# A change to a kernel

A Trainium2 kernel in raw Bass. Each change is traced through the code before it is run; then its result is given, and at the end why.

## The inputs

From the reference program:

~~~python
D_MODEL = 1024
BATCH = 1
SEQ = 2048
DEPTH = 1
D_MIX = D_MODEL
D_LRU = D_MIX // 2
D_HY = D_MIX - D_LRU
LRU_HEADS = 8
LRU_HEAD_DIM = D_LRU // LRU_HEADS
LRU_CONV = 4
LRU_C = 8.0
HY_ORDER = 2
HY_CONV = 3
HY_BANDS = 16
HY_EMB = 2 * HY_BANDS + 1
HY_FFN = 64
HY_FAST_DECAY_PCT = 0.3
HY_SLOW_DECAY_PCT = 1.5
HY_DECAY_TARGET = 1e-2
D_IN = 2 * D_LRU + (HY_ORDER + 1) * D_HY
N_GROUPS = 4
EXPERTS_PER_GROUP = 8
N_EXPERTS = N_GROUPS * EXPERTS_PER_GROUP
TOP_K = 2
D_EXPERT = D_MODEL // 2
MOE_BLOCK = 128
EPS = 1e-6
kernel_name = "hybrid_lru_hyena_hmoe_encoder"
~~~

The reference program's inputs, by name, type and shape:

~~~text
x: float32 [1, 2048, 1024]
norm_mix_g: float32 [1, 1024]
w_in: float32 [1, 1024, 2560]
lru_conv_w: float32 [1, 4, 512]
lru_conv_b: float32 [1, 512]
lru_wr_f: float32 [1, 8, 64, 64]
lru_br_f: float32 [1, 512]
lru_wi_f: float32 [1, 8, 64, 64]
lru_bi_f: float32 [1, 512]
lru_lambda_f: float32 [1, 512]
lru_wr_b: float32 [1, 8, 64, 64]
lru_br_b: float32 [1, 512]
lru_wi_b: float32 [1, 8, 64, 64]
lru_bi_b: float32 [1, 512]
lru_lambda_b: float32 [1, 512]
hy_conv_w: float32 [1, 3, 1536]
hy_conv_b: float32 [1, 1536]
hy_filt_w1: float32 [1, 33, 64]
hy_filt_b1: float32 [1, 64]
hy_filt_freq1: float32 [1, 64]
hy_filt_w2: float32 [1, 64, 64]
hy_filt_b2: float32 [1, 64]
hy_filt_freq2: float32 [1, 64]
hy_filt_w3: float32 [1, 64, 2048]
hy_skip: float32 [1, 2, 512]
grp_norm_lru_g: float32 [1, 512]
grp_norm_hy_g: float32 [1, 512]
w_out: float32 [1, 1024, 1024]
norm_ffn_g: float32 [1, 1024]
router_group_w: float32 [1, 1024, 4]
router_group_b: float32 [1, 4]
router_expert_w: float32 [1, 1024, 32]
router_expert_b: float32 [1, 32]
exp_w1: float32 [1, 32, 1024, 512]
exp_w3: float32 [1, 32, 1024, 512]
exp_w2: float32 [1, 32, 512, 1024]
norm_final_g: float32 [1024]
~~~

## The kernel

This version passes the check below. Parts that the changes do not touch are left out, as marked.

~~~python
import math
from contextlib import ExitStack
import numpy as np
import concourse.bass as bass
from concourse import mybir
from concourse.bass import ds
P = 128
SEQ, D = 2048, 1024
CH = 512
KC = D // P
CT = CH // P
NCHUNK = SEQ // 512
EPS = 1e-6
N = 2 * SEQ
R = 64
N1, N2 = P, N // P
HALF = N1 // 2
PAIRS = N2 // 2
NT = 16
N_GROUPS, PER_GROUP = 4, 8
N_EXP = N_GROUPS * PER_GROUP
D_EXP = 512
N_BLOCKS = SEQ * 2 // P + N_EXP
LEAD = 2
N_SLOTS = (LEAD + N_BLOCKS) * P
IDX_COLS = LEAD + N_BLOCKS + 2
F32, F16, I32 = mybir.dt.float32, mybir.dt.float16, mybir.dt.int32
# ... lines 28 to 31 left out
    def __init__(self, eng, sem, base=0):
        self.eng, self.sem, self.base, self.n = eng, sem, base, 0
# ... lines 34 to 37 left out
BASE = 16
# ... lines 39 to 55 left out
def in_place(nc, ctx, name, shape):
    offset = -(-nc.sbuf_base // 32) * 32
    low = ctx.enter_context(nc.sbuf_tensor(f"{name}_lo", shape, F32R))
    return low, nc.alloc_sbuf_tensor_at(f"{name}_raw", shape, F32, offset=offset)
def norm_and_filters(nc, dram, h_hi, h_lo, X, invn, ident, kst_out, marks):
    GROUPS = 4
# ... lines 62 to 65 left out
    with ExitStack() as ctx:
        sb = lambda name, shape, dt=F32: ctx.enter_context(nc.sbuf_tensor(name, shape, dt))
        sem = PhaseSemaphores(nc, ctx)
        feats_in, vec_in, w2_in, gain_in, ident_in, f_in = (sem(n, 0) for n in ("feats_in", "vec_in", "w2_in", "gain_in", "ident_in", "f_in"))
        x_in, dec_in = [sem(f"x_in{g}", 0) for g in range(GROUPS)], [sem(f"dec_in{s}", 0) for s in range(4)]
# ... lines 71 to 84 left out
        gain = sb("gain", [P, D])
# ... lines 86 to 97 left out
        pair = lambda name: ctx.enter_context(nc.psum_tensor(name, [P, 2, CH], F32))
        pk, pa = [pair("fk0"), pair("fk1")], [pair("fp0"), pair("fp1")]
        flat = [pk[n // 2][:, n % 2, :] for n in range(4)]
        junk = pa[1].rearrange("p a n -> p (a n)")
        per = NT // GROUPS
        FIRST = 6
        order = [*range(1, N2), 0]
# ... lines 105 to 157 left out
        def _(pe):
# ... lines 159 to 177 left out
            def generate(j):
                if j >= 2:
                    pe.wait_ge(k_ready, j - 1)
                for o in range(2):
                    for h in range(2):
                        rows, out = slice(R * h, R * h + R), slice(R * (h ^ o), R * (h ^ o) + R)
# ... lines 184 to 216 left out
        def _(act):
            for g in range(GROUPS):
                act.dma_start(X[:, g * per:(g + 1) * per, :], x_t[:, g * per:(g + 1) * per, :]).then_inc(x_in[g], 16)
            def square(first, last):
                for i in range(first, last):
                    if i % per == 0:
                        act.wait_ge(x_in[i // per], 16)
                    if i:
                        act.wait_ge(squares, i)
                    act.activation(junk, X[:, i, :], ACT.Square, accum_out=ssq[:, i:i + 1]).then_inc(squares, 1)
            def root(n):
# ... lines 228 to 330 left out
Q_CONV_W, Q_CONV_B, Q_BR, Q_BI, Q_LAM = 0, 4, (5, 7), (6, 8), (9, 10)
Q_HW, Q_HB, Q_GA, N_Q = 11, 20, 23, 25
Q_EXP = (25, 26)
def project_and_lru(nc, dram, h_hi, h_lo, invn, ident, ps, kst_out, marks):
    with ExitStack() as ctx:
        sb = lambda name, shape, dt=F32: ctx.enter_context(nc.sbuf_tensor(name, shape, dt))
        sem = PhaseSemaphores(nc, ctx)
# ... lines 338 to 341 left out
        exp_ready, tanh_ready, sqrt_ready, scanned, y_ready, y_out = (
# ... lines 343 to 358 left out
        I, Q = [spread_out.rearrange("p b l g n -> p (b l g n)"), hc[:, 1, :]], tst.rearrange("p t n -> p (t n)")
# ... lines 360 to 378 left out
        after = lambda f, n=3: 4 * f + n + 1
# ... lines 380 to 387 left out
        marks.update(weighed=weighed, xraw=xraw, WG=WG, fs=fs, mm_done=mm_done, evac=evac, tr_evac=tr_evac, xc_ready=xc_ready, sa_out=sa_out,
                     gates_done=after(gate_place[CT - 1] + 3), projected=after(place["g", CT - 1]),
                     last_chunk=lambda n: after(place["g", CT - 1], n))
        block = yield
        @block.sync
        def _(sp):
# ... lines 394 to 401 left out
            def store_y(c):
                sp.wait_ge(y_ready, c + 1)
                sp.dma_start(dram["YT"][:, :, c, :].rearrange("t p n -> p t n"), Q.rearrange("p (t n) -> p t n", n=P)).then_inc(y_out, 16)
            rows = [("lru_conv_w", Q_CONV_W), ("lru_conv_b", Q_CONV_B), ("lru_br_f", 5), ("lru_bi_f", 6),
# ... lines 406 to 449 left out
        def _(pe):
            def project(j):
                f, s = place[TILES[j]], j % 2
                pe.wait_ge(w_low, j + 1)
                for n in range(NCHUNK):
                    at_least(pe, evac, after(f - 1, n))
                    out = pj[n].rearrange("p (t q) -> p t q", q=P)
                    for k in range(KC):
                        cols = slice(k * P, k * P + P)
                        hi, lo = h_hi[:, 4 * n:4 * n + 4, cols], h_lo[:, 4 * n:4 * n + 4, cols]
# ... lines 460 to 475 left out
            def gate_quarters(c):
                pe.wait_ge(xc_ready, c + 1)
                pe.wait_ge(wg_in, 16 * 8 * (c + 1))
                for kind in range(2):
                    for n in range(NCHUNK):
# ... lines 481 to 483 left out
                        for d in range(2):
                            for h in range(2):
                                rows, out = halves[h], halves[h ^ d]
# ... lines 487 to 631 left out
        def _(dve):
# ... lines 633 to 676 left out
            def gate_result(c):
                by_row = lambda a: a.rearrange("p (n q) -> p n q", n=HALF)
                for n in range(NCHUNK):
                    rows = slice(n * HALF // NCHUNK, (n + 1) * HALF // NCHUNK)
# ... lines 681 to 743 left out
def conv(nc, dram, h_at, ps, kst_out, marks):
    with ExitStack() as ctx:
        sb = lambda name, shape, dt=F32: ctx.enter_context(nc.sbuf_tensor(name, shape, dt))
        sem = PhaseSemaphores(nc, ctx)
# ... lines 748 to 758 left out
        at = lambda name, shape, offset, dt=F32: nc.alloc_sbuf_tensor_at(name, shape, dt, offset=offset)
# ... lines 760 to 858 left out
        def _(pe):
# ... lines 860 to 883 left out
            def inverse(n):
# ... lines 885 to 936 left out
        def _(act):
# ... lines 938 to 948 left out
            def high(k):
                if k % 2 == 0:
                    act.wait_ge(wo_in[k // 2], 16)
                act.activation(w_hi[:, k, :], w_raw[:, k, :], ACT.Copy, scale=gAB[:, k // 4, k % 4:k % 4 + 1]).then_inc(w_high, 1)
# ... lines 953 to 962 left out
            for l in range(NT):
# ... lines 964 to 967 left out
                act.activation(spread_out[:, c % 3, l % 2 * 2, :], (pz, *pk)[l % 3][:, 0, :], ACT.Copy).then_inc(a_act, 1)
# ... lines 969 to 982 left out
        def _(dve):
# ... lines 984 to 1000 left out
            def low(k):
                dve.wait_ge(w_high, k + 1)
                dve.scalar_tensor_tensor(out=w_lo[:, k, :], in0=w_raw[:, k, :], scalar=gAB[:, k // 4, k % 4:k % 4 + 1], in1=w_hi[:, k, :].bitcast(F32),
                                         op0=ALU.mult, op1=ALU.subtract).then_inc(w_low, 1)
# ... lines 1005 to 1038 left out
    B, Inv = np.zeros((HALF, 2, N2, 2, N2)), np.zeros((HALF, 2, N2, 2, N2))
# ... lines 1040 to 1072 left out
def output_projection(nc, dram, ident, marks):
    NL = N_GROUPS + N_EXP
    with ExitStack() as ctx:
        sb = lambda name, shape, dt=F32: ctx.enter_context(nc.sbuf_tensor(name, shape, dt))
        sem = PhaseSemaphores(nc, ctx)
        stage_in, gate_in = [sem(f"stage5_in{s}", 0) for s in range(3)], [sem(f"gate5_in{s}", 0) for s in range(2)]
        y_in, x_in = [sem(f"y_in{s}", 0) for s in range(4)], [sem(f"x5_in{s}", 0) for s in range(2)]
# ... lines 1080 to 1089 left out
        LG, tables, next_phase = yield sem
# ... lines 1091 to 1093 left out
        X2 = sb("X2", [P, 4, D])
        rw, both = sb("rw", [P, KC, R]), sb("both", [P, NL])
        rb = sb("rb", [P, NL])
        gain = sb("gain_ffn", [P, D])
# ... lines 1098 to 1104 left out
        junk = sb("junk5", [P, D])
        st = sb("st5", [P, 2, 12])
        bank = lambda name: ctx.enter_context(nc.psum_tensor(name, [P, 512], F32))
# ... lines 1108 to 1115 left out
        def at_least(eng, s, count):
            if count > 0:
                eng.wait_ge(s, count)
        @block.sync
        def _(sp):
# ... lines 1121 to 1130 left out
            def load_x(t):
                at_least(sp, x2_ready, 2 * t - 2)
                for g in range(2):
                    sp.dma_start(xt[HALF * g:HALF * g + HALF, t % 2, :], x_t[t, g]).then_inc(x_in[t % 2], 16)
# ... lines 1135 to 1165 left out
            sp.wait_ge(table_in, 16 * len(tables))
        @block.gpsimd
        def _(pool):
            def order_quarters(t):
                pool.wait_ge(h_ready, t + 1)
                at_least(pool, h_out, 16 * t)
                pool.tensor_copy(h_quarters[:, :, :, :], h[:, t % 2, :].rearrange("p (q a k) -> p q k a", q=4, k=KC)).then_inc(quartered, 1)
# ... lines 1173 to 1185 left out
        def _(pe):
            def collect(t):
                pe.wait_ge(stage_in[t // 2 % 3], 16 * (t // 6) + 16)
                at_least(pe, zb_split, t)
                for g in range(2):
                    rows = slice(g * HALF, g * HALF + HALF)
# ... lines 1192 to 1212 left out
            def logits(n, tiles=slice(0, 2)):
# ... lines 1214 to 1217 left out
                for k in range(KC):
                    rows = slice(k % 2 * R, k % 2 * R + R)
# ... lines 1220 to 1266 left out
        def _(act):
            def first_half(t):
# ... lines 1269 to 1271 left out
                act.activation(sq[:, s, :], yt[:, t % 4, :], ACT.Square).then_inc(sq_ready, 1)
                at_least(act, projB, 2 * t - 2)
                act.activation(y_hi[:, s, 0, :], yt[:, t % 4, :], ACT.Copy).then_inc(ya_round, 1)
            def second_half(t):
# ... lines 1276 to 1280 left out
                act.activation(junk[:, 0:CH], z[:, s, :], ACT.Square, accum_out=st[:, s, 8:9]).then_inc(z_squared, 1)
                act.wait_ge(z_turned, t + 1)
                act.activation(y_hi[:, s, 1, :], pz[:, :], ACT.Copy).then_inc(zb_round, 1)
            def turned(t):
                for b in range(2):
                    act.wait_ge(tr, 2 * t + b + 1)
                    at_least(act, lg_mm, t // 2)
                    act.activation(hT[:, 4 * b:4 * b + 4, t % 2, :], by_k(pt[b]), ACT.Copy).then_inc(hT_ready, 1)
                act.wait_ge(quartered, t + 1)
                act.dma_start(dram["H2"][t * P:t * P + P, :], h_quarters.rearrange("p q k a -> p (q k a)")).then_inc(h_out, 16)
            def copy_logits(n):
                act.wait_ge(lg_mm, n + 1 + n // (NT // 2 - 1))
                at_least(act, folded, n)
                act.activation(lgS[:, :], lgT, ACT.Copy).then_inc(lg_copied, 1)
            first_half(0)
            second_half(0)
            for t in range(NT):
                s, q = t % 2, t % 4
                act.wait_ge(ms_inv, t + 1)
                act.activation(st[:, s, 4:6], st[:, s, 2:4], ACT.Sqrt).then_inc(rms_ready, 1)
# ... lines 1301 to 1308 left out
                act.dma_start(dram["X2"][t], X2[:, q, :]).then_inc(x2_out[q], 16)
                at_least(act, s2_ready, t)
                act.wait_ge(z_squared, min(t + 2, NT))
                act.activation(junk[:, :], X2[:, q, :], ACT.Square, accum_out=st[:, s, 9:10]).then_inc(s2_ready, 1)
                act.wait_ge(ms2_inv, t + 1)
                act.activation(st[:, s, 7:8], st[:, s, 6:7], ACT.Sqrt).then_inc(rs2, 1)
# ... lines 1315 to 1320 left out
        def _(dve):
            def add_bias(n):
                dve.wait_ge(folded, n + 1)
                dve.tensor_tensor(LG[:, 2 * n:2 * n + 2, :], pl, rb[:, :].unsqueeze(1).broadcast_to([P, 2, NL]), ALU.add).then_inc(lg_ready, 1)
# ... lines 1325 to 1331 left out
            def split_a(t):
# ... lines 1333 to 1335 left out
                dve.tensor_tensor(y_lo[:, s, 0, :], yt[:, t % 4, :], y_hi[:, s, 0, :].bitcast(F32), ALU.subtract).then_inc(ya_split, 1)
            def split_b(t):
                s = t % 2
                dve.wait_ge(zb_round, t + 1)
                dve.tensor_tensor(y_lo[:, s, 1, :], pz[:, :], y_hi[:, s, 1, :].bitcast(F32), ALU.subtract).then_inc(zb_split, 1)
# ... lines 1341 to 1343 left out
            for t in range(NT):
# ... lines 1345 to 1349 left out
                dve.tensor_scalar(st[:, s, 0:1], psq[:, 0:1], 1.0 / CH, EPS, ALU.mult, ALU.add).then_inc(ms, 1)
                dve.wait_ge(ms, t + 1)
                dve.reciprocal(st[:, s, 2:4], st[:, s, 0:2]).then_inc(ms_inv, 1)
# ... lines 1353 to 1355 left out
                dve.wait_ge(x_in[s], 32 * (t // 2) + 32)
# ... lines 1357 to 1377 left out
                dve.tensor_scalar(st[:, s, 10:11], st[:, s, 9:10], 1.0 / D, EPS, ALU.mult, ALU.add).then_inc(ms2, 1)
                dve.wait_ge(ms2, t + 1)
                dve.reciprocal(st[:, s, 6:7], st[:, s, 10:11]).then_inc(ms2_inv, 1)
# ... lines 1381 to 1385 left out
                dve.scalar_tensor_tensor(out=h[:, s, :], in0=X2[:, q, :], scalar=st[:, s, 7:8],
                                         in1=gain[:, :], op0=ALU.mult, op1=ALU.mult).then_inc(h_ready, 1)
            add_bias(NT // 2 - 1)
        yield
def route(nc, marks):
    NL = N_GROUPS + N_EXP
    FAR = 99.0
    with ExitStack() as ctx:
        sem = PhaseSemaphores(nc, ctx)
        steps, e_ready, exp_done, M_ready, counted = (sem(n) for n in ("r_steps", "e_ready", "exp_done", "M_ready", "counted"))
        place_ready, idx_mm, hit = sem("place_ready"), sem("idx_mm"), sem("hit")
        row_ready, col_ready, weight_mm = sem("row_ready"), sem("col_ready"), sem("weight_mm")
# ... lines 1398 to 1404 stand in the diff
            cursor[where] = offset + math.prod(shape[1:]) * (2 if dt == F16 else 4)
            return nc.alloc_sbuf_tensor_at(name, shape, dt, offset=offset)
        tri, ones, pos8, thr, tok, line, again, pad, quarter = (tables[n] for n in ("tri", "ones", "pos8", "thr", "tok", "line", "again", "pad", "quarter"))
        hit16, row16, col16 = (put("wy", n, [P, 2, NT, width], F16) for n, width in (("hit16", IDX_COLS), ("row16", P), ("col16", IDX_COLS)))
        row, col = put("wy", "row", [P, 2, NT, P], F32R), put("wy", "col", [P, 2, NT, 2, IDX_COLS], F32R)
        gates, g_hi, g_lo, slots = put("wy", "gates", [P, 2, NT]), put("wy", "g_hi", [P, 2, NT], F32R), put("wy", "g_lo", [P, 2, NT], F32R), put("wy", "slots", [P, 2, NT], I32)
        sb = lambda name, shape, dt=F32: put("xg", name, shape, dt)
        blank, token, pick = sb("blank", [P, IDX_COLS]), sb("token", [P, IDX_COLS], F16), sb("pick", [P, 4, 4, P // 4], F16)
# ... lines 1413 to 1418 left out
        M = [sb(f"M{i}", [P, NT, N_GROUPS, PER_GROUP]) for i in range(2)]
        Ms, tri16, ones16 = sb("Ms", [P, N_EXP, NT], F16), sb("tri16", [P, P], F16), sb("ones16", [P, P], F16)
        base, total = sb("base", [P, N_EXP * NT]), sb("total", [P, N_EXP])
        over = sb("over", [P, N_EXP, NT - 1])
        nb, cum = sb("nb", [P, N_EXP]), sb("cum", [P, N_EXP])
# ... lines 1424 to 1429 stand in the diff
        block = yield
        @block.gpsimd
        def _(pool):
            by_quarter = ident[:, :].rearrange("p (j b) -> p j b", j=4)
# ... lines 1434 to 1462 left out
        def _(act):
            act.activation(tri16[:, :], tri[:, :], ACT.Copy).then_inc(tables_ready, 1)
            act.activation(ones16[:, :], ones[:, :], ACT.Copy).then_inc(tables_ready, 1)
# ... lines 1466 to 1469 left out
            for c in range(2):
                act.wait_ge(hit, BASE + 2 * c + 2)
                act.activation(row[:, c, :, :], row16[:, c, :, :], ACT.Copy).then_inc(row_ready, 1)
        @block.vector
        def _(dve):
# ... lines 1475 to 1487 left out
            dve.tensor_tensor(e4[:, :, :], lg, over_last(m4[:, :], 4), ALU.subtract).then_inc(e_ready, 1)
# ... lines 1489 to 1493 left out
            dve.tensor_tensor(ex[:, :], m2[:, :], m1[:, :], ALU.subtract).then_inc(e_ready, 1)
# ... lines 1495 to 1529 left out
            for c in range(2):
                dve.tensor_tensor(hit16[:, c, :, :], across(line[:, 0:IDX_COLS], IDX_COLS), over_last(place[:, 0, c, :], IDX_COLS), ALU.is_equal).then_inc(hit, 1)
                dve.tensor_tensor(row16[:, c, :, :], across(line[:, :], P), over_last(place[:, 1, c, :], P), ALU.is_equal).then_inc(hit, 1)
                dve.wait_ge(hit, BASE + 2 * c + 2)
                dve.tensor_tensor(col16[:, c, :, :], hit16[:, c, :, :], over_last(tok[:, :], IDX_COLS), ALU.mult).then_inc(place_ready, 1)
            step(dve.tensor_copy(g_hi[:, :, :], gates[:, :, :]))
            step(dve.tensor_tensor(g_lo[:, :, :], gates[:, :, :], g_hi[:, :, :].bitcast(F32), ALU.subtract))
            def weigh(c, parts=(0, 1)):
                for part in parts:
                    g = (g_hi, g_lo)[part]
                    dve.tensor_tensor(col[:, c, :, part, :], hit16[:, c, :, :], over_last(g[:, c, :].bitcast(F32), IDX_COLS), ALU.mult).then_inc(col_ready, 1)
            weigh(0, (0,))
            dve.wait_ge(idx_mm, BASE + 1)
            dve.tensor_scalar(token[:, :], pr[:, 0:IDX_COLS], 1.0, 1.0, ALU.max, ALU.subtract).then_inc(token_ready, 1)
            step(dve.tensor_scalar(blank[:, :], pr[:, 0:IDX_COLS], 0.0, pad[:, 0:1], ALU.is_equal, ALU.mult))
            dve.scalar_tensor_tensor(out=spot[:, :], in0=pr[:, 0:IDX_COLS], scalar=-1.0, in1=blank[:, :], op0=ALU.add, op1=ALU.add).then_inc(idx_set, 1)
            dve.wait_ge(picked, BASE + 1)
# ... lines 1547 to 1552 stand in the diff
                dve.tensor_tensor(weight[:, :], weight[:, :], pw[:, IDX_COLS:2 * IDX_COLS], ALU.add).then_inc(weight_set, 1)
            marks["set_weight"] = set_weight
        yield
def experts(nc, dram, ident, marks):
    with ExitStack() as ctx:
        sb = lambda name, shape, dt=F32: ctx.enter_context(nc.sbuf_tensor(name, shape, dt))
        sem = PhaseSemaphores(nc, ctx)
        FT = D_EXP // P
        SLABS = KC + FT
# ... lines 1562 to 1576 stand in the diff
        marks["wh_at"] = -(-nc.sbuf_base // 32) * 32
        wh = [sb("wh_hi", [P, KC, D], F32R), sb("wh_lo", [P, KC, D], F32R)]
        marks["wy_at"] = nc.sbuf_base
# ... lines 1580 to 1591 stand in the diff
        py = [bank("pyy0"), bank("pyy1")]
        marks["banks"] = p1, p3, bank("pidx"), bank("pweights"), bank("pquarter")
        marks["ident"] = ident
        x_turned = xT.rearrange("p (j k b) -> p k j b", j=4, k=KC)
        by_part = lambda w, j: w[:, j:j + 2, :].rearrange("p t (c f) -> p c t f", c=2)
        by_j = lambda x: x.rearrange("p k (j b) -> p k j b", j=4)
        def per_block(eng, name, body, following=None, on=lambda e, r: None):
            B = eng.alloc_register(f"block_{name}")
            eng.reg_mov(B, 0)
            def blocks_of(e, r):
                n = eng.value_load(nblk[0:1, 0, ds(e, 1)], min_val=1, max_val=NT)
                with eng.Fori(0, n):
                    body(e, eng.snap(B))
                    on(e, r)
                    eng.reg_add(B, B, 1)
            with eng.Fori(0, N_EXP // 2 - (1 if following else 0)) as e2:
                for r in range(2):
                    blocks_of(e2 * 2 + r, r)
                    if following:
# ... lines 1611 to 1617 stand in the diff
            dve.memset(py[0][:, :], 0.0)
            dve.memset(py[1][:, :], 0.0).then_inc(y_done, 1)
        marks["clear_results"] = clear_results
        block = yield
        @block.sync
        def _(sp):
            with sp.Fori(0, N_EXP) as e:
                for pair in range(PAIRS):
                    if pair < D_PAIRS:
                        sp.wait_ge(lowered, BASE + (e - 1) * D_PAIRS + pair + 1)
                    else:
                        sp.wait_ge(lowered_last, BASE + e)
                    j = 2 * pair
                    if pair < H_PAIRS:
                        for c, name in enumerate(("exp_w1", "exp_w3")):
                            src = dram[name].rearrange("o e (p k) f -> p (o e) k f", p=P)[:, ds(e, 1), j:j + 2]
                            sp.dma_start(slabs[:, pair, c], src.rearrange("p a k f -> p (a k) f")).then_inc(raw_in[pair], 16)
                    else:
                        for k in (j - KC, j - KC + 1):
                            src = dram["exp_w2"].rearrange("o e (k p) f -> p (o e) k f", p=P)[:, ds(e, 1), k]
                            sp.dma_start(raw[:, KC + k, :], src.rearrange("p a f -> p (a f)")).then_inc(raw_in[pair], 16)
        @block.gpsimd
        def _(pool):
            def gather_first():
                for j in range(4):
                    pool.indirect_dma_start(out=xg[:, j, :], out_offset=None, in_=quarter_rows,
                                            in_offset=bass.IndirectOffsetOnAxis(ap=idx[:, j, LEAD:LEAD + 1], axis=0)).then_inc(xg_in, 16)
            def gather(B):
                pool.tensor_copy(cur[:, :], idx[:, :, ds(B + LEAD, 1)].rearrange("p j a -> p (j a)")).then_inc(idx_ready, 1)
                pool.wait_ge(idx_ready, BASE + B)
                pool.sem_inc(pool_passed, 1)
                for j in range(4):
                    pool.indirect_dma_start(out=xg[:, j, :], out_offset=None, in_=quarter_rows,
                                            in_offset=bass.IndirectOffsetOnAxis(ap=cur[:, j:j + 1], axis=0)).then_inc(xg_in, 16)
            def gather_after(B):
                pool.wait_ge(trx, BASE + B + 1)
                pool.wait_ge(xg_in, B * 64 + 64)
                gather(B + 1)
            def scatter(B):
                pool.wait_ge(y_evac, BASE + B + 1)
                pool.tensor_copy(cur_spot[:, :], spot[:, ds(B, 1)]).then_inc(spot_ready, 1)
                pool.wait_ge(spot_ready, BASE + B + 1)
                pool.sem_inc(pool_passed, 1)
# ... lines 1661 to 1666 stand in the diff
            def added(B):
# ... lines 1668 to 1673 stand in the diff
            gather_after(0)
            split_last(0, 0, 0)
            def body(e, B):
                scatter(B)
# ... lines 1678 to 1689 stand in the diff
            pe.reg_mov(e1, 0)
            pe.reg_mov(place1, 0)
            def products(acc, hi, lo, k, whi, wlo, n):
                for i, (x, w) in enumerate(((hi, whi), (hi, wlo), (lo, whi))):
                    mm = pe.matmul(acc[:, :], x[:, k, :], w, start=(k == 0 and i == 0), stop=(k == n - 1 and i == 2))
# ... lines 1695 to 1699 left out
            def y(B):
                e, place = pe.snap(e1), pe.snap(place1)
                pe.wait_ge(alo_ready, BASE + B + 1)
                pe.wait_ge(y_evac, BASE + B + 1)
                for k in range(FT):
                    if k == 0:
                        pe.wait_ge(lowered, BASE + e * D_PAIRS + D_PAIRS)
                    elif k == 2:
                        pe.wait_ge(lowered_last, BASE + e + 1)
# ... lines 1709 to 1714 left out
            def body(e, B):
                pe.wait_ge(a_ready, BASE + B + 1)
                for k in range(KC):
                    if k % 4 == 0:
                        pe.wait_ge(xlo_ready, BASE + B * 2 + k // 4 + 1)
                    if k % 2 == 0:
                        pe.wait_ge(lowered, BASE + e * D_PAIRS + k // 2 + 1)
                    for acc, cols in ((p1, slice(0, D_EXP)), (p3, slice(D_EXP, 2 * D_EXP))):
                        mm = products(acc, x_hi, x_lo, k, wh[0][:, k, cols], wh[1][:, k, cols], KC)
                    mm.then_inc(used, 1)
# ... lines 1725 to 1732 left out
        def _(act):
            def split_x(B):
                act.wait_ge(trx, BASE + B + 1)
                for h in range(2):
                    some = slice(4 * h, 4 * h + 4)
                    act.activation(by_j(x_hi[:, some, :]), x_turned[:, some], ACT.Copy).then_inc(xhi_ready, 1)
# ... lines 1739 to 1749 stand in the diff
                    j = 2 * pair
                    act.wait_ge(raw_in[pair], BASE + (e + 1) * 32)
                    if pair < H_PAIRS:
                        act.wait_ge(used, BASE + B * KC + j + 2 - KC)
                        act.activation(by_part(wh[0], j), slabs[:, pair], ACT.Copy).then_inc(rounded, 1)
                    else:
                        act.wait_ge(y_done, BASE + B + 1)
                        act.activation(wy[0][:, r * FT + j - KC:r * FT + j - KC + 2, :], raw[:, j:j + 2, :], ACT.Copy).then_inc(rounded, 1)
            split_w(0, 0, 0, range(H_PAIRS))
# ... lines 1759 to 1765 stand in the diff
            def body(e, B):
                split_a(B)
                store_y(B)
                act.wait_ge(used, BASE + B * KC + KC)
                act.wait_ge(a_ready, BASE + B + 1)
                act.activation(s1[:, :], p1[:, :], ACT.Silu).then_inc(s_ready, 1)
# ... lines 1772 to 1780 stand in the diff
                for h in range(2):
                    some = slice(4 * h, 4 * h + 4)
                    dve.wait_ge(xhi_ready, BASE + B * 2 + h + 1)
                    dve.tensor_tensor(by_j(x_lo[:, some, :]), x_turned[:, some], by_j(x_hi[:, some, :]).bitcast(F32), ALU.subtract).then_inc(xlo_ready, 1)
            def turn(B):
                dve.wait_ge(xg_in, B * 64 + 64)
                dve.wait_ge(xhi_ready, BASE + B * 2)
                dve.wait_ge(xlo_ready, BASE + B * 2)
                dve.transpose(xT[:, :], xg.rearrange("p j d -> p (j d)")).then_inc(trx, 1)
                dve.wait_ge(trx, BASE + B + 1)
            def split_a(B):
# ... lines 1792 to 1805 stand in the diff
            split_x(0)
            split_w(0, 0, 0, range(2, H_PAIRS))
            marks["set_weight"]()
            split_w(0, 0, 0, range(H_PAIRS, D_PAIRS))
            def body(e, B):
# ... lines 1811 to 1815 left out
                split_x(B + 1)
            split_a(per_block(dve, "dve", body, split_w))
        yield
def final_norm(nc, dram, marks):
    with ExitStack() as ctx:
# ... lines 1821 to 1836 stand in the diff
                    sp.dma_start(gain[:, :], dram["norm_final_g"].partition_broadcast(P)).then_inc(gain_in, 16)
            for t in range(NT):
                sp.wait_ge(o_ready, t + 1)
                for g in range(2):
                    sp.dma_start(out_t[t, g], x[HALF * g:HALF * g + HALF, t, :]).then_inc(o_out, 16)
            sp.wait_ge(o_out, 32 * NT)
# ... lines 1843 to 1858 stand in the diff
                dve.wait_ge(squared, t + 1)
                dve.tensor_scalar(st[:, t, 1:2], st[:, t, 0:1], 1.0 / D, EPS, ALU.mult, ALU.add).then_inc(mean, 1)
# ... lines 1861 to 1874 stand in the diff
    return dict(tri=np.triu(np.ones((P, P), np.float32), 1), ones=np.ones((P, P), np.float32),
                pos8=np.broadcast_to(np.arange(8, dtype=np.float32) - 99, (P, 8)).copy(),
                thr=np.broadcast_to(P * np.arange(1, NT, dtype=np.float32), (P, NT - 1)).copy(),
                tok=(tau[None] * P + p[:, None] + 1).astype(np.float32), pad=(SEQ + 1 + p[:, None]).astype(np.float32), quarter=(p[:, None] // 32).astype(np.float32), line=np.broadcast_to(np.arange(P, dtype=np.float32), (P, P)).copy(),
                again=np.broadcast_to(np.tile((tau > 0).astype(np.float32), N_EXP), (P, N_EXP * NT)).copy())
def build(nc, dram):
    for name, shape, dt in (("L", [2, P, NT, CH], F32), ("YT", [NT, P, CT, P], F32), ("KA", [2, P, N2, CH], F32), ("SA", [2, P, N2, CH], F32), ("SI", [2, P, N2, CH], F32),
                            ("H2", [SEQ, D], F32), ("X2", [NT + 1, P, D], F32)):
        dram[name] = nc.dram_tensor(f"scratch_{name}", shape, dt, kind="Internal").ap()
    with ExitStack() as ctx:
        sb = lambda stack, name, shape, dt=F32: stack.enter_context(nc.sbuf_tensor(name, shape, dt))
# ... lines 1886 to 1889 left out
        marks = {"pool_dma": [carried(n, 0) for n in ("pt_swapped", "xc_exchanged", "exchanged")]}
        with ExitStack() as phase:
# ... lines 1892 to 1903 left out
            filters.send((project_sem, convolve_sem))
# ... lines 1905 to 1911 left out
            convolve.send(output_sem)
            with nc.Block() as block:
                project.send(block)
                convolve.send(block)
            next(convolve, None)
            next(project, None)
        weight, spot = sb(ctx, "weight", [P, IDX_COLS]), sb(ctx, "spot", [P, IDX_COLS], I32)
        nblk = sb(ctx, "nblk", [P, 2, N_EXP], I32)
        xt_at = -(-nc.sbuf_base // 32) * 32
        LG = sb(ctx, "LG", [P, NT, N_GROUPS + N_EXP])
# ... lines 1922 to 1936 stand in the diff
            expert.send(block)
            final.send(block)
        for p in (final, expert, routing):
            next(p, None)
_INS = ["x", "norm_mix_g", "w_in", "lru_conv_w", "lru_conv_b", "lru_wr_f", "lru_br_f", "lru_wi_f", "lru_bi_f", "lru_lambda_f",
# ... lines 1942 to 1945 left out
def kernel(**inputs):
# ... lines 1947 to 1951 left out
    arrays, dram = {}, {}
    tables = {**transform_tables(), **routing_tables()}
# ... lines 1954 to 1956 left out
        dram[name] = nc.dram_tensor(f"in_{name}_dram", a.shape, _mybir.dt.from_np(a.dtype), kind="ExternalInput").ap()
# ... lines 1958 to 1961 left out
~~~

## The check

Each version is built for the chip and then run in the instruction-level simulator with its race detector on. The run must end, and the outputs must be finite and agree with the reference within bounds. A version can fail by a data race, a semaphore race, a deadlock, NaN or inf, wrong values, a read of memory that it has not written, or a refusal by the build. The simulator fills memory that was never written with NaN and refuses most reads of bytes that still belong to an earlier tile.

## Change 1, to the kernel above

~~~diff
--- before.py
+++ after.py
@@ -1398,7 +1398,7 @@
         idx_set, weight_set = sem("idx_set"), sem("weight_set")
         token_ready, picked, tables_ready, pick_ready = sem("token_ready"), sem("picked"), sem("tables_ready"), sem("pick_ready")
         marks.update(idx_set=idx_set, weight_mm=weight_mm, weight_set=weight_set)
-        LG, weight, idx, spot, nblk, tables = yield sem
+        LG, weight, idx, spot, nblk, tables, late_row, late_out = yield sem
         cursor = dict(wy=marks["wy_at"], xg=marks["xg_at"])
         def put(where, name, shape, dt=F32):
             offset = -(-cursor[where] // 32) * 32
@@ -1424,6 +1424,7 @@
         pos = sb("pos", [P, NT, N_EXP])
         sl = sb("sl", [P, 2, NT])
         ex, one1 = sb("ex", [P, NT]), sb("one1", [P, NT])
+        late_tile = put("wy", "late_tile", [P, IDX_COLS], I32)
         assert cursor["wy"] <= marks["wy_end"] and cursor["xg"] <= marks["xg_end"]
         pp, pt, pr, pw, pq = marks["banks"]
         ident = marks["ident"]
@@ -1547,6 +1548,11 @@
             dve.tensor_scalar(idx.rearrange("p j n -> p (j n)"), pq[:, 0:4 * IDX_COLS], quarter[:, 0:1], None, ALU.add).then_inc(idx_set, 1)
             weigh(0, (1,))
             weigh(1)
+            dve.wait_ge(idx_set, BASE + 2)
+            step(dve.tensor_scalar(late_row[:, :], spot[:, :], SEQ - 1, None, ALU.min))
+            step(dve.tensor_scalar(late_out[:, :], late_row[:, :], HALF - 1, 5, ALU.bitwise_and, ALU.logical_shift_left))
+            step(dve.tensor_scalar(late_tile[:, :], late_row[:, :], 6, None, ALU.arith_shift_right))
+            dve.tensor_tensor(late_out[:, :], late_out[:, :], late_tile[:, :], ALU.add).then_inc(weight_set, 1)
             def set_weight():
                 dve.wait_ge(weight_mm, BASE + 1)
                 step(dve.tensor_copy(weight[:, :], pw[:, 0:IDX_COLS]))
@@ -1562,15 +1568,17 @@
         PAIRS, H_PAIRS = SLABS // 2, KC // 2
         raw_in = [sem(f"raw_in{r}") for r in range(PAIRS)]
         pool_passed, act_passed = sem("pool_passed"), sem("act_passed")
-        xg_in, y_out, all_added = sem("xg_in", 0), sem("ye_out", 0), sem("all_added", 0)
-        marks["all_added"] = all_added
+        xg_in, y_out, mostly_added = sem("xg_in", 0), sem("ye_out", 0), sem("mostly_added", 0)
+        marks["mostly_added"] = mostly_added
         rounded, lowered, lowered_last, used = sem("w_rnd"), sem("w_low"), sem("w_low_last"), sem("w_used")
-        D_PAIRS = PAIRS - 1
+        D_PAIRS, LAST = PAIRS - 1, N_EXP - 1
         spot_ready, y_added = sem("spot_ready"), sem("y_added")
+        late_ready, late_in, late_stored = sem("late_ready"), [sem(f"late_in{i}", 0) for i in range(2)], sem("late_stored", 0)
+        marks["late_in"] = late_in
         idx_ready, trx, xhi_ready, xlo_ready = sem("idx_ready"), sem("trx"), sem("xhi_ready"), sem("xlo_ready")
         s_ready, a_ready, tra, ahi_ready, alo_ready, y_done, y_evac = (
             sem(n) for n in ("s_ready", "a_ready", "tra", "ahi_ready", "alo_ready", "y_done", "y_evac"))
-        nblk, idx, spot, weight, xT = yield sem
+        nblk, idx, spot, weight, xT, late_row, late_out = yield sem
         marks["raw_at"] = -(-nc.sbuf_base // 32) * 32
         raw = sb("w_raw", [P, SLABS, D])
         slabs = raw.rearrange("p s d -> p (s d)").rearrange("p (r c t f) -> p r c t f", c=2, t=2, f=D_EXP)
@@ -1580,12 +1588,14 @@
         wy = [sb("wy_hi", [P, 2 * FT, D], F32R), sb("wy_lo", [P, 2 * FT, D], F32R)]
         marks["wy_end"] = nc.sbuf_base
         cur, cur_spot = sb("curidx", [P, 4], I32), sb("curspot", [P, 1], I32)
+        cur_late = sb("curlate", [P, 2, 3], I32)
         marks["xg_at"] = nc.sbuf_base
         xg = sb("xg", [P, 4, D // 4])
+        x_hi_at = -(-nc.sbuf_base // 32) * 32
         x_hi, x_lo = sb("x_hi", [P, KC, P], F32R), sb("x_lo", [P, KC, P], F32R)
         s1, a = sb("s1", [P, D_EXP]), sb("a", [P, D_EXP])
         a_hi, a_lo = sb("a_hi", [P, FT, P], F32R), sb("a_lo", [P, FT, P], F32R)
-        yb = sb("yb", [P, D])
+        yb, yb_last = sb("yb", [P, D]), nc.alloc_sbuf_tensor_at("yb_last", [P, D], F32, offset=x_hi_at)
         marks["xg_end"] = nc.sbuf_base
         bank = lambda name: ctx.enter_context(nc.psum_tensor(name, [P, 512], F32))
         p1, p3, pta = bank("p1"), bank("p3"), bank("pta")
@@ -1611,7 +1621,7 @@
                         following(e2 * 2 + r + 1, eng.snap(B), 1 - r)
             if following:
                 blocks_of(N_EXP - 2, 0)
-                following(N_EXP - 1, eng.snap(B), 1)
+                following(LAST, eng.snap(B), 1)
                 blocks_of(N_EXP - 1, 1)
             return eng.snap(B)
         def clear_results(dve):
@@ -1661,6 +1671,8 @@
                 pool.indirect_dma_start(out=rows, out_offset=bass.IndirectOffsetOnAxis(ap=cur_spot[:, :], axis=0),
                                         in_=yb[:, :], in_offset=None, compute_op=ALU.add).then_inc(y_out, 16)
             def split_last(e, B, r):
+                if e is LAST:
+                    return
                 pool.wait_ge(rounded, BASE + e * PAIRS + PAIRS)
                 hi, lo = (v[:, r * FT + 2:r * FT + 4, :] for v in wy)
                 pool.tensor_tensor(lo, raw[:, SLABS - 2:SLABS, :], hi.bitcast(F32), ALU.subtract).then_inc(lowered_last, 1)
@@ -1668,6 +1680,7 @@
                 pool.wait_ge(y_out, B * 16 + 16)
                 pool.sem_inc(y_added, 1)
             rows = dram["X2"].rearrange("t p d -> (t p) d")
+            token_rows = dram["X2"][0:NT].rearrange("t p d -> (t p) d")
             quarter_rows = dram["H2"].rearrange("t (q d) -> (t q) d", q=4)
             pool.wait_ge(marks["idx_set"], BASE + 2)
             gather_first()
@@ -1678,12 +1691,33 @@
                 gather_after(B + 1)
                 added(B)
             B = per_block(pool, "pool", body, split_last)
-            for last in range(2):
-                scatter(B + last)
-                added(B + last)
-            pool.sem_inc(all_added, 1)
+            pool.wait_ge(used, BASE + B * KC)
+            pool.sem_inc(mostly_added, 1)
             pool.wait_ge(xg_in, B * 64 + 128)
             pool.sem_inc(pool_passed, 1)
+            pool.wait_ge(marks["weight_set"], BASE + 2)
+            for last in range(2):
+                for i, rows_of in enumerate((late_row, late_out, spot)):
+                    pool.tensor_copy(cur_late[:, last, i:i + 1], rows_of[:, ds(B + last, 1)]).then_inc(late_ready, 1)
+            for t in range(NT):
+                pool.wait_ge(marks["x_in"][t], 16)
+            pool.wait_ge(late_ready, BASE + 6)
+            for last, y in enumerate((yb, yb_last)):
+                pool.wait_ge(y_evac, BASE + B + last + 1)
+                pool.sem_inc(pool_passed, 1)
+                pool.indirect_dma_start(out=rows, out_offset=bass.IndirectOffsetOnAxis(ap=cur_late[:, last, 2:3], axis=0),
+                                        in_=y[:, :], in_offset=None, compute_op=ALU.add).then_inc(y_out, 16)
+                pool.wait_ge(y_out, B * 16 + 16 * last + 16)
+                pool.sem_inc(pool_passed, 1)
+            for last in range(2):
+                pool.indirect_dma_start(out=marks["x_late"][:, last, :], out_offset=None, in_=token_rows,
+                                        in_offset=bass.IndirectOffsetOnAxis(ap=cur_late[:, last, 0:1], axis=0)).then_inc(late_in[last], 16)
+            pool.wait_ge(marks["o_out"], 32 * NT)
+            for last in range(2):
+                pool.wait_ge(marks["late_normed"], last + 1)
+                pool.indirect_dma_start(out=dram["out"].rearrange("o t d -> (o t) d"), out_offset=bass.IndirectOffsetOnAxis(ap=cur_late[:, last, 1:2], axis=0),
+                                        in_=marks["x_late"][:, last, :], in_offset=None).then_inc(late_stored, 16)
+                pool.wait_ge(late_stored, 16 * last + 16)
         @block.tensor
         def _(pe):
             e1, place1 = pe.alloc_register("expert1"), pe.alloc_register("place1")
@@ -1739,11 +1773,14 @@
             def split_a(B):
                 act.wait_ge(tra, BASE + B + 1)
                 act.activation(a_hi[:, :, :], pta.rearrange("p (k n) -> p k n", k=FT), ACT.Copy).then_inc(ahi_ready, 1)
-            def store_y(B):
+            def store_y(B, out=yb):
                 act.wait_ge(y_done, BASE + B + 1)
-                act.wait_ge(y_added, BASE + B)
+                if out is yb:
+                    act.wait_ge(y_added, BASE + B)
+                else:
+                    act.wait_ge(xlo_ready, BASE + B * 2)
                 for c in range(2):
-                    copy = act.activation(yb[:, c * 512:(c + 1) * 512], py[c][:, :], ACT.Copy, scale=weight[:, ds(B, 1)])
+                    copy = act.activation(out[:, c * 512:(c + 1) * 512], py[c][:, :], ACT.Copy, scale=weight[:, ds(B, 1)])
                 copy.then_inc(y_evac, 1)
             def split_w(e, B, r, some=range(PAIRS)):
                 for pair in some:
@@ -1759,7 +1796,7 @@
             split_x(0)
             act.wait_ge(marks["weight_mm"], BASE + 1)
             split_w(0, 0, 0, range(H_PAIRS, PAIRS))
-            act.wait_ge(marks["weight_set"], BASE + 1)
+            act.wait_ge(marks["weight_set"], BASE + 2)
             act.wait_ge(a_ready, BASE + 1)
             act.activation(s1[:, 0:1], a[:, 0:1], ACT.Silu).then_inc(act_passed, 1)
             act.wait_ge(act_passed, BASE + 1)
@@ -1772,9 +1809,8 @@
                 split_x(B + 1)
             B = per_block(act, "act", body, split_w)
             split_a(B)
-            for last in range(2):
-                store_y(B + last)
-            act.sem_inc(act_passed, 1)
+            store_y(B)
+            marks["store_last"] = lambda: store_y(B + 1, yb_last)
         @block.vector
         def _(dve):
             def split_x(B):
@@ -1792,14 +1828,14 @@
                 dve.wait_ge(ahi_ready, BASE + B + 1)
                 dve.tensor_tensor(a_lo[:, :, :], pta.rearrange("p (k n) -> p k n", k=FT), a_hi[:, :, :].bitcast(F32), ALU.subtract).then_inc(alo_ready, 1)
             def split_w(e, B, r, some=range(D_PAIRS)):
-                for pair in some:
+                for pair in (range(PAIRS) if e is LAST else some):
                     j = 2 * pair
                     dve.wait_ge(rounded, BASE + e * PAIRS + pair + 1)
                     if pair < H_PAIRS:
                         dve.tensor_tensor(by_part(wh[1], j), slabs[:, pair], by_part(wh[0], j).bitcast(F32), ALU.subtract).then_inc(lowered, 1)
                     else:
                         hi, lo = (v[:, r * FT + j - KC:r * FT + j - KC + 2, :] for v in wy)
-                        dve.tensor_tensor(lo, raw[:, j:j + 2, :], hi.bitcast(F32), ALU.subtract).then_inc(lowered, 1)
+                        dve.tensor_tensor(lo, raw[:, j:j + 2, :], hi.bitcast(F32), ALU.subtract).then_inc(lowered if pair < D_PAIRS else lowered_last, 1)
             dve.memset(a[:, :], 0.0).then_inc(a_ready, 1)
             split_w(0, 0, 0, range(2))
             turn(0)
@@ -1821,16 +1857,20 @@
         sem = PhaseSemaphores(nc, ctx)
         gain_in, o_out = sem("gain8_in", 0), sem("o_out", 0)
         x_in = [sem(f"x8_in{t}", 0) for t in range(NT)]
-        squared, mean, inverse, root, o_ready = (sem(n, 0) for n in ("f_squared", "f_mean", "f_inverse", "f_root", "f_out"))
+        squared, mean, inverse, root, o_ready, late_normed = (sem(n, 0) for n in ("f_squared", "f_mean", "f_inverse", "f_root", "f_out", "late_normed"))
+        marks.update(x_in=x_in, o_out=o_out, late_normed=late_normed)
         yield sem
         at = lambda name, shape, offset: nc.alloc_sbuf_tensor_at(name, shape, F32, offset=offset)
         x, junk = at("xfin", [P, NT, D], marks["wh_at"]), at("junk8", [P, 2, D], marks["raw_at"])
-        gain, st = at("gain_fin", [P, D], marks["raw_at"] + 8 * D), at("st8", [P, NT, 4], marks["raw_at"] + 12 * D)
+        gain, st = at("gain_fin", [P, D], marks["raw_at"] + 8 * D), at("st8", [P, NT + 2, 4], marks["raw_at"] + 12 * D)
+        marks["x_late"] = x_late = at("x_late", [P, 2, D], marks["raw_at"] + 16 * D)
+        tile = lambda t: x[:, t, :] if t < NT else x_late[:, t - NT, :]
         out_t = dram["out"].rearrange("o (n l g) d -> l g n (o d)", g=2, l=NT)
+        STORE = 5
         block = yield
         @block.sync
         def _(sp):
-            sp.wait_ge(marks["all_added"], 1)
+            sp.wait_ge(marks["mostly_added"], 1)
             for t in range(NT):
                 sp.dma_start(x[:, t, :], dram["X2"][t]).then_inc(x_in[t], 16)
                 if t == 0:
@@ -1843,16 +1883,20 @@
         @block.scalar
         def _(act):
             def square(t):
-                act.wait_ge(x_in[t], 16)
+                act.wait_ge(x_in[t] if t < NT else marks["late_in"][t - NT], 16)
                 if t >= 2:
                     act.wait_ge(squared, t - 1)
-                act.activation(junk[:, t % 2, :], x[:, t, :], ACT.Square, accum_out=st[:, t, 0:1]).then_inc(squared, 1)
+                act.activation(junk[:, t % 2, :], tile(t), ACT.Square, accum_out=st[:, t, 0:1]).then_inc(squared, 1)
             square(0)
-            for t in range(NT):
-                if t + 1 < NT:
+            for t in range(NT + 2):
+                if t == STORE:
+                    marks["store_last"]()
+                if t + 1 < NT + 2 and t + 1 != NT:
                     square(t + 1)
                 act.wait_ge(inverse, t + 1)
                 act.activation(st[:, t, 3:4], st[:, t, 2:3], ACT.Sqrt).then_inc(root, 1)
+                if t + 1 == NT:
+                    square(NT)
         @block.vector
         def _(dve):
             def invert(t):
@@ -1861,14 +1905,16 @@
                 dve.wait_ge(mean, t + 1)
                 dve.reciprocal(st[:, t, 2:3], st[:, t, 1:2]).then_inc(inverse, 1)
             invert(0)
-            for t in range(NT):
-                if t + 1 < NT:
+            for t in range(NT + 2):
+                if t + 1 < NT + 2 and t + 1 != NT:
                     invert(t + 1)
                 dve.wait_ge(root, t + 1)
                 if t == 0:
                     dve.wait_ge(gain_in, 16)
-                dve.scalar_tensor_tensor(out=x[:, t, :], in0=x[:, t, :], scalar=st[:, t, 3:4], in1=gain[:, :],
-                                         op0=ALU.mult, op1=ALU.mult).then_inc(o_ready, 1)
+                dve.scalar_tensor_tensor(out=tile(t), in0=tile(t), scalar=st[:, t, 3:4], in1=gain[:, :],
+                                         op0=ALU.mult, op1=ALU.mult).then_inc(o_ready if t < NT else late_normed, 1)
+                if t + 1 == NT:
+                    invert(NT)
         yield
 def routing_tables():
     tau, p = np.arange(NT), np.arange(P)
@@ -1922,15 +1968,16 @@
         tables = {name: sb(ctx, f"{name}_table", list(dram[name].shape)) for name in ("tri", "ones", "pos8", "thr", "tok", "quarter", "line", "again", "pad")}
         xT = nc.alloc_sbuf_tensor_at("xT", [P, D], F32, offset=xt_at)
         idx = nc.alloc_sbuf_tensor_at("idx", [P, 4, IDX_COLS], I32, offset=xt_at + 4 * D)
-        assert xt_at + 4 * D + 16 * IDX_COLS <= nc.sbuf_base - 32
+        late_row, late_out = (nc.alloc_sbuf_tensor_at(n, [P, IDX_COLS], I32, offset=xt_at + 4 * D + -(-16 * IDX_COLS // 32) * 32 + i * -(-4 * IDX_COLS // 32) * 32) for i, n in enumerate(("late_row", "late_out")))
+        assert xt_at + 4 * D + 24 * IDX_COLS + 96 <= nc.sbuf_base
         routing, expert, final = route(nc, marks), experts(nc, dram, ident, marks), final_norm(nc, dram, marks)
         last_sems = [next(p) for p in (routing, expert, final)]
         output.send((LG, tables, last_sems))
         with nc.Block() as block:
             output.send(block)
         next(output, None)
-        expert.send((nblk, idx, spot, weight, xT))
-        routing.send((LG, weight, idx, spot, nblk, tables))
+        expert.send((nblk, idx, spot, weight, xT, late_row, late_out))
+        routing.send((LG, weight, idx, spot, nblk, tables, late_row, late_out))
         next(final)
         with nc.Block() as block:
             routing.send(block)
~~~

### Trace

1. The hunks, in order.
- route: takes `late_row`, `late_out`; new `late_tile` [P, 68] I32 in the wy region (IDX_COLS = 2 + 64 + 2 = 68).
- route DVE: waits `idx_set` ≥ BASE+2, four integer ops, the last increments `weight_set`.
- experts: `all_added` becomes `mostly_added`; new `LAST`, `late_ready`, `late_in`, `late_stored`, `cur_late`, and `yb_last` aliased on `x_hi`.
- The last expert's final pair moves from Pool `split_last` to DVE `split_w`.
- Pool tail rewritten: early release, index copies, two scatter-adds, two gathers, two scatters into `out`.
- ACT: `store_y` takes `out`; the `weight_set` wait rises to BASE+2; the last store is deferred, and one `act_passed` increment goes.
- final_norm: two extra tiles in `x_late`, `st` grows to NT+2, `STORE = 5`, SP waits on `mostly_added`.
- build: `late_row` and `late_out` placed after `idx`.

2. Placement. `idx` is 16·68 = 1088 B, already a multiple of 32. Each late table is 272 B, rounded to 288, so the end is xt_at + 4096 + 1664. The assert needs 4096 + 1632 + 96 = 5824 B. `LG` is 16·36·4 = 2304 B. The tables give tri 512, ones 512, pos8 32, thr 60, tok 64, quarter 4, line 512, again 2048, pad 4, total 3748 B. The sum is 6052 or more, so the assert holds. The late tables span offsets 5184 to 5744, and `again` spans about 4000 to 6048, so they alias `again`. Its reader lies in left-out routing lines; the new writes follow `wait_ge(idx_set, BASE + 2)`, and `idx_set` results come after slot counting.

3. The wy region holds 2·8·1024·4 = 65536 B. Existing users: 4352 + 8192 + 4352 + 16384 + 17408 + 512 = 51200 B. `late_tile` adds 272 B, which fits. `x_late` lies at raw_at + 16384 to 24576, after `st` (12288 + 288) and inside the 49152 B of `raw`.

4. Index arithmetic. `spot` is token slot − 1, or for a blank −1 + 2049 + p = 2048 + p. `min` with 2047 clamps blanks to row 2047. Row r = l·128 + g·64 + n maps through `(n l g)` to n·32 + l·2 + g, which equals (r & 63) << 5 plus r >> 6. The mapping is right. Blank lanes all gather row 2047, normalise it identically and write `out` row 2047 (63·32 + 31). The Trainium skill, "DMA: Bandwidth & Descriptors", warns that repeated scatter destinations keep one writer's data; all writers here carry the same values, gathered after both adds. Operands are I32 in SBUF throughout, and the shift op pairs with a bitwise op.

5. Does `late_tile` in `wy` collide with the ACT weight copies? `wy_hi` is 32768 B, and offset 51200 lies in `wy_lo` (rows 4 and up: 32768 + 4·4096 = 49152), the r = 1 half. It is first written for expert 1 by DVE `split_w`, behind many DVE instructions and waits on `rounded`; Pool's `split_last` writes rows 6 to 7, from 57344, clear of it.

6. `weight_set` now has two DVE increments, in queue order: the `late_out` add, then the weight add. ACT and Pool both wait for BASE+2, the full count, so no partial value is tested.

7. `e is LAST`: the loop passes expressions, and only the explicit call passes `LAST`. Pool returns, and DVE runs six pairs, with pair 5 incrementing `lowered_last` to BASE+32, which PE's `BASE + e + 1` needs for e = 31. The previous increment, by Pool for expert 30, must precede it. DVE waits `rounded` for expert 31 pair 5, which needs `raw_in[5]`, whose load by SP waited `lowered_last` ≥ BASE+31. That orders the two.

8. The early release. With B the final block count, the pipeline lags by two: `scatter(B)` and `added(B)` in body b handle slot b, and slots B, B+1 remain. `added(B-1)` waits `y_out` ≥ 16·B, so all loop scatters have landed before `mostly_added`. SP then writes `x` over `wh` (65536 B). PE's last `wh` reads increment `used` to BASE + B·8, which Pool now waits for. DVE's `wh[1]` writes and `wh[0]` reads precede those matmuls through `lowered`.

9. `gain` (raw rows 2), `junk` (rows 0 to 1), `st` (row 3) and `x_late` (rows 4 to 5) overlay H pairs of `raw`: `slabs` pair r covers 2048 floats, rows 2r and 2r+1. Their last readers are the expert-31 `split_w` on ACT and DVE. PE waits `lowered` ≥ BASE + 31·5 + k//2 + 1 before the `used` increments, which covers pairs 0 to 3. This needs expert 31 to have a block, which `min_val=1` takes for granted. The writes therefore follow those reads.

10. X2 hazard: SP reads `dram["X2"][t]` while slots B and B+1 are outstanding. Pool waits on every `x_in[t]` ≥ 16 before the adds, and waits `y_out` between them: 16B+16, then 16B+32. Gathers follow the second wait. Late scatters wait for `o_out` ≥ 512 and `late_normed`, and are serialised through `late_stored`. Tokens missing a contribution in the early pass are overwritten.

11. `yb_last` over `x_hi`: `store_y(B+1)` waits `y_done` ≥ BASE+B+2 and `xlo_ready` ≥ BASE + 2B + 2. `split_x` runs for 0 to B, giving 2(B+1) increments, so the wait is met and covers DVE's last read of `x_hi`, and through `xhi_ready` ACT's last write. PE's last read is body B−1, before its final `y` matmul that raises `y_done`; the Trainium skill, "TensorE: Matmul & The Clock Gate", states that matmuls complete in program order. The alias is safe.

12. Deadlock test. ACT runs `store_y(B)` (needs `y_added` ≥ BASE+B, done), then squares 0 to 5, then the deferred store. PE's `y` needs `y_evac` from the first store only. Pool's adds need `y_evac` BASE+B+1 and +2, both supplied without Pool. `square(16)` comes after root 15, so `o_ready` reaches 16 without the late tiles. At t = 16 ACT runs `square(17)`, waiting `late_in[1]`, issued before Pool's `o_out` wait. DVE runs `invert(16)` after tile 15, then `invert(17)`, then root 17's wait; ACT's sqrt 16 needs `inverse` ≥ 17, already given. No cycle forms.

13. Semaphore races. `y_out` increments in the tail follow full waits. `cur_late` gets six disjoint writes, read after `late_ready` ≥ BASE+6. The removed `act.sem_inc(act_passed, 1)` has no printed waiter above BASE+1. How `PhaseSemaphores` supplies four more semaphores, and any end-of-phase handling, is left out. `o_out` ≥ 512 is the full count for both SP and Pool.

14. Weighing. No printed line yields a fault. The riskiest new access is SP's load of `x` over `wh` before the expert phase ends, closed by `pool.wait_ge(used, BASE + B * KC)`. Next are the X2 adds, closed by the `x_in` waits. Residual risk lies in the duplicate row-2047 scatter and the integer ops at build. The forecast is a pass.

Verdict before the run: it passes the check (chance of passing: 66 in 100).

### Result

The version passed the check. It also gave the right result on a Trainium2 chip.

## Why change 1 passed

A near version failed with a data race:

~~~text
RaceCondition: Single-core race (core 0)
WRITE(out_0_dram) without proper synchronization with prior op WRITE(out_0_dram) that updates late_stored to 16, but this WRITE only waited on late_stored >= 0 since its last clear or decrement (64 increments before that are not counted). Both are SDMA packets (numbered per (queue, engine) ring, over the whole run, in the order their producers registered them): prior is packet #266 on SWDGE queue 0 (qPoolDynamic) engine 0; current is packet #267 on SWDGE queue 0 (qPoolDynamic) engine 8: different SDMA engines of one queue, and nothing but a waited semaphore orders packets across engines. Remed [cut]
[cut]
~~~

From that version to this one (the hunks that bear on the fault; 7 others are left out):

~~~diff
--- before.py
+++ after.py
@@ -1715,5 +1718,5 @@
                 pool.indirect_dma_start(out=dram["out"].rearrange("o t d -> (o t) d"), out_offset=bass.IndirectOffsetOnAxis(ap=cur_late[:, last, 1:2], axis=0),
                                         in_=marks["x_late"][:, last, :], in_offset=None).then_inc(late_stored, 16)
-            pool.wait_ge(late_stored, 32)
+                pool.wait_ge(late_stored, 16 * last + 16)
         @block.tensor
         def _(pe):
~~~

The most fragile place is the pair of late scatters into `dram["out"]`. `late_row` clamps `spot` with `SEQ - 1`, so every blank lane of either slot maps to `out` row 63·32 + 31 = 2047. A token routed to both slots is also named twice.

The deciding rule is in the message: nothing but a waited semaphore orders packets across engines. The Trainium skill, "DMA: Bandwidth & Descriptors", agrees that a shared queue does not order two DMAs.

The scatter line stands in both versions. Here `pool.wait_ge(late_stored, 16 * last + 16)` sits inside the loop, so the second scatter is issued only after `late_stored` reaches 16.

The near version had a single `pool.wait_ge(late_stored, 32)` after the loop. Its message names a write to `out_0_dram` that updates `late_stored` to 16 (packet #266, engine 0) and a later write that waited only for `late_stored >= 0` (packet #267, engine 8). These match the first and second scatter. The shared row is likely 2047, though the message does not name it.

Both gathers follow both adds, so the colliding rows likely carry equal values. Harm on a chip from the near version: not run. The regular stores to `out` are ordered by `pool.wait_ge(marks["o_out"], 32 * NT)`.

The trace in hindsight. Step 10 decided it: the late scatters are "serialised through `late_stored`". It gave no reason, step 4 treated row 2047 only within one scatter, and step 14 ranked other accesses higher.

Step 13 is false in "four more semaphores". There are five: `late_ready`, two `late_in`, `late_stored` and `late_normed`. Step 12 is too wide in "both supplied without Pool": the deferred store follows squares 0 to 5, whose loads SP starts only after Pool's `mostly_added`. Pool gives that increment before its adds, so there is still no cycle.

Step 2 rested on the left-out reader of `again`. Steps 11 and 12 rested on left-out PE lines, and step 13 on `PhaseSemaphores`.

The result settles that the integer ops build. The chip run shows that any repeated row-2047 indices gave the right output for these inputs.

To carry over. When two indirect scatters from one queue can name the same destination row, for example through clamped padding indices, check that the issuing engine waits for the first one's full completion count before it issues the second, not only once after both.
